# A change to a kernel

A Trainium2 kernel in raw Bass. Each change is traced through the code before it is run; then its result is given, and at the end why.

## The inputs

From the reference program:

~~~python
D_MODEL = 2048
BATCH = 1
SEQ = 128
DEPTH = 2
DEC_BATCH = 1
DEC_SEQ = 128
PAST_LEN = 128
GRID_W = 64
HEAD_DIM = 128
H_A = 6
H_B = 6
KV_B = 2
REP_B = H_B // KV_B
G_C = 4
C_GROUP = 128
W_A = H_A * HEAD_DIM
W_B = H_B * HEAD_DIM
W_C = G_C * C_GROUP
MIX_WIDTH = W_A + W_B + W_C
NA_ROWS = 8
NA_COLS = 16
WIN = 128
BLK = 128
CHUNK = 128
D_FF = -(-8 * D_MODEL // (3 * 256)) * 256
N_MOD = 6
ROPE_BASE = 10000.0
NORM_EPS = 1e-6
ATTN_SCALE = HEAD_DIM ** -0.5
Q_A = 0
K_A = Q_A + W_A
V_A = K_A + W_A
Q_B = V_A + W_A
K_B = Q_B + W_B
V_B = K_B + KV_B * HEAD_DIM
U_C = V_B + KV_B * HEAD_DIM
V_C = U_C + W_C
IN_WIDTH = V_C + W_C
kernel_name = 'hybrid_prefix_diffusion_step'
_drawn_inputs = setup_inputs
def setup_inputs(seed: int = 0) -> dict:
    key = jax.random.key(seed)
    ks = jax.random.split(key, 26)
    def nrm(k, shape, s):
        return jax.random.normal(k, shape, jnp.float32) * s
    D = D_MODEL
    return {
        'x_prompt': nrm(ks[0], (BATCH, SEQ, D), 1.0),
        'x_sample': nrm(ks[1], (DEC_BATCH, DEC_SEQ, D), 1.0),
        'cache_a_k': nrm(ks[2], (DEC_BATCH, DEPTH, H_A, PAST_LEN, HEAD_DIM), 1.0),
        'cache_a_v': nrm(ks[3], (DEC_BATCH, DEPTH, H_A, PAST_LEN, HEAD_DIM), 1.0),
        'cache_b_k': nrm(ks[4], (DEC_BATCH, DEPTH, KV_B, PAST_LEN, HEAD_DIM), 1.0),
        'cache_b_v': nrm(ks[5], (DEC_BATCH, DEPTH, KV_B, PAST_LEN, HEAD_DIM), 1.0),
        'c': nrm(ks[6], (DEC_BATCH, D), 1.0),
        'c_ctx': nrm(ks[7], (D,), 1.0),
        'mod_w': nrm(ks[8], (DEPTH, D, N_MOD * D), 0.5 * D ** -0.5),
        'mod_b': nrm(ks[9], (DEPTH, N_MOD * D), 0.02),
        'norm_mix_pre': 1.0 + nrm(ks[10], (DEPTH, D), 0.05),
        'norm_mix_post': 1.0 + nrm(ks[11], (DEPTH, D), 0.05),
        'norm_ffn_pre': 1.0 + nrm(ks[12], (DEPTH, D), 0.05),
        'norm_ffn_post': 1.0 + nrm(ks[13], (DEPTH, D), 0.05),
        'w_in': nrm(ks[14], (DEPTH, D, IN_WIDTH), D ** -0.5),
        'w_out': nrm(ks[15], (DEPTH, MIX_WIDTH, D), MIX_WIDTH ** -0.5),
        'rpb_a': nrm(ks[16], (DEPTH, H_A, 2 * NA_ROWS - 1, 2 * NA_COLS - 1), 0.3),
        'sink_b': nrm(ks[17], (DEPTH, KV_B, REP_B), 1.0),
        'gmlp_ln_g': 1.0 + nrm(ks[18], (DEPTH, W_C), 0.05),
        'gmlp_ln_b': nrm(ks[19], (DEPTH, W_C), 0.02),
        'gmlp_w': nrm(ks[20], (DEPTH, G_C, CHUNK, CHUNK), CHUNK ** -0.5),
        'gmlp_b': 1.0 + nrm(ks[21], (DEPTH, G_C, CHUNK), 0.1),
        'w_gate': nrm(ks[22], (DEPTH, D, D_FF), D ** -0.5),
        'w_up': nrm(ks[23], (DEPTH, D, D_FF), D ** -0.5),
        'w_down': nrm(ks[24], (DEPTH, D_FF, D), D_FF ** -0.5),
    }
def setup_inputs(seed=0):
    import zlib
    import numpy as np
    out = dict(_drawn_inputs(seed))
    spreads = {}
    factors = {'norm_mix_post': 2.707,
     'norm_ffn_post': 2.92,
     'rpb_a': 5.05,
     'sink_b': 8.0,
     'gmlp_ln_g': 4.256,
     'gmlp_ln_b': 8.0,
     'cache_b_k': 2.89}
    for name, (base, spread) in spreads.items():
        noise = np.random.default_rng([zlib.crc32(name.encode()), seed]).standard_normal(out[name].shape)
        drawn = base * np.exp(spread * noise) if base else spread * noise
        out[name] = __import__('jax').numpy.asarray(drawn.astype(out[name].dtype))
    for name, factor in factors.items():
        out[name] = (out[name] * factor).astype(out[name].dtype)
    return out
~~~

## The kernel

This version passes the check below. Parts that the changes do not touch are left out, as marked.

~~~python
from contextlib import ExitStack
import numpy as np
import concourse.bass as bass
from concourse import mybir
F32 = mybir.dt.float32
F32R = mybir.dt.float32r
ALU = mybir.AluOpType
ACT = mybir.ActivationFunctionType
AX_X = mybir.AxisListType.X
P = 128
D = 2048
KD = D // P
DEPTH = 2
CH = 512
ND = D // CH
NH = 6
# ... lines 17 to 22 left out
FFC = FF // CH
# ... lines 24 to 28 left out
GRID = 64
KB = 2
UNIT = KD // KB
RING = 4
LEAD = 4
IN_ONE = {1: range(0, 4), 5: range(4, 8)}
IN_FIRST, IN_SECOND = {3: range(0, 4)}, {3: range(4, 8)}
LOAD_ONE = {0: [0], 1: [1], 2: [2], 3: [3], 4: [4], 5: [5], 6: [6], 7: [7]}
# ... lines 37 to 43 stand in the diff
        return [(s, b) for b in range(ND) for s in range(2)]
    return [(s, b) for s in range(2) for b in range(ND)]
TURN_AT = {((0,), 2): (2,), ((0,), 6): (3,), ((0,), 12): (4,), ((0,), 14): (5,), ((1,), 2): (6,), ((1,), 6): (7,)}
def scaled_by_act(l, which, i):
# ... lines 48 to 57 stand in the diff
    return g - RING if g - RING not in EXTRA else g - 2 * RING
# ... lines 59 to 77 left out
def dve_op(v, i, s=0):
    return (MOD_DVE.index(v) * MPIECES + i) * 2 + s
def ring_piece(m=None, j=0, v=None, i=0):
    if v is None:
        return m * UNIT + j + MPIECES * sum(d < vector_of(m) for d in MOD_DVE)
# ... lines 83 to 110 stand in the diff
    return m if m < MOD_INIT else vector_tail(vector_of(m))
# ... lines 112 to 122 left out
START_FETCH = {g + 3 + h: (m, js[2 * h:2 * h + 2]) for g, (m, js) in START_MOD.items() for h in range(2)}
# ... lines 124 to 127 left out
class Plan:
# ... lines 129 to 131 left out
        self.at = {}
        self.turn_bank = 0
# ... lines 134 to 161 left out
        self.at[key] = (self.unit, self.mod, dict(self.use))
    def mods(self, n):
        self.mod += n
        self.takes(["M", "T"], n)
# ... lines 166 to 175 left out
    def turn(self):
        self.turn_bank ^= 1
        return self.take(("X0", "X1")[self.turn_bank])
    def acc(self):
        self.acc_bank = (self.acc_bank + 1) % 4
        return self.take(BANKS[self.acc_bank])
    def pre(self, l, which):
        self.mark((l, "pre", which))
        self.at[(l, "pre_uses", which)] = [self.take(f"X{i % 2}") for i in range(2 * ND)]
# ... lines 185 to 206 stand in the diff
    plan = Plan()
# ... lines 208 to 212 left out
    with ExitStack() as ctx:
        def sem(name):
            return ctx.enter_context(nc.semaphore(name))
        def sb(name, shape, dt=F32, at=ctx):
            return at.enter_context(nc.sbuf_tensor(name, shape, dt))
# ... lines 218 to 234 left out
        acc = sb("acc", [P, 2, 2, 2 * CH], F32, ffn)
# ... lines 236 to 248 left out
        bias = sb("bias", [P, NH, P])
        turned_b = sb("turned_b", [P, 8, P])
        prob = sb("prob", [P, 2, NH, 2 * P])
        pt = sb("pt", [P, 12, P])
# ... lines 253 to 257 left out
        edge = sb("edge", [P, P])
# ... lines 259 to 273 left out
        junk = sb("junk", [P, CH])
# ... lines 275 to 281 stand in the diff
        msum = sb("msum", [P, 2])
        clear = sb("clear", [P, len(BANKS)])
        rmax = sb("rmax", [P, 4, NH])
        nmax = sb("nmax", [P, 4, NH])
        den = sb("den", [P, 4, NH])
# ... lines 287 to 290 left out
        PADW = 2 * GRID - 1
# ... lines 292 to 304 left out
        w_used = sem("w_used")
# ... lines 306 to 311 left out
        att_loaded = sem("att_loaded")
# ... lines 313 to 316 left out
        dve_own = sem("dve_own")
# ... lines 318 to 336 left out
        pn_ready = sem("pn_ready")
        vmv_ready = sem("vmv_ready")
        vrstd_ready = sem("vrstd_ready")
        vn_ready = sem("vn_ready")
# ... lines 341 to 344 left out
        def weights(g):
            if g not in EXTRA:
                return whi[:, g % RING], wlo[:, g % RING]
            edge, e = EXTRA[g]
# ... lines 349 to 382 left out
        def z_complete(engine, l):
            for b in ("A0", "A1", "B0", "B1"):
                engine.wait_ge(freed[b], plan.at[(l, "att")][2][b] + 1)
# ... lines 386 to 392 left out
        N_ATT = 12
        block = ctx.enter_context(nc.Block())
        @block.sync
        def _(sp):
# ... lines 397 to 420 left out
            def mod_chunk(m, l, js=range(UNIT), col=None):
                for j in js:
                    q = ring_piece(m, j)
                    if m < MOD_INIT:
                        src = a["mod_w"][l, j * KB * P:(j + 1) * KB * P, col * CH:(col + 1) * CH]
                        mod_room(q)
                        sp.dma_start(mraw[:, q % RING], src.rearrange("(t p) n -> p t n", p=P)).then_inc(
                            mraw_landed[q % RING], 16)
                    else:
                        lv, v = divmod(vector_of(m), 6)
                        mod_piece(q, lv, ND * (m % ND) + j // 2, v * D + j % 2 * KB * CH)
# ... lines 432 to 442 left out
            def start_load(q):
                _, c, j = start_piece(q)
# ... lines 445 to 451 left out
            for q in range(LEAD, ND * QUARTER):
                start_load(q)
                if q in START_FETCH:
                    m, js = START_FETCH[q]
                    mod_chunk(m, 0, js, start_chunk(m))
            for q in range(ND * QUARTER, ND * QUARTER + LEAD + 1):
                if q in START_FETCH:
                    m, js = START_FETCH[q]
                    mod_chunk(m, 0, js)
            for l in range(DEPTH):
                if l:
                    u, _, _ = plan.at[(l, "win")]
                    w = a["w_in"][l]
                    both(u, w, 0, js=range(LEAD, UNIT))
                    for i in range(1, W_INC):
                        both(i + u, w, i * CH)
                u, m, _ = plan.at[(l, "out")]
                w = a["w_out"][l]
# ... lines 470 to 481 stand in the diff
                    u, _, _ = plan.at[(l, "up", g)]
                    both(u, a["w_gate"][l], c0 * CH, js=range(0 if g else LEAD, UNIT))
# ... lines 484 to 487 left out
                    u, m, _ = plan.at[(l, "down", g)]
# ... lines 489 to 504 left out
        def _(pool):
            own = [0]
            def link(ins):
                own[0] += 1
                ins.then_inc(pool_own, 1)
                pool.wait_ge(pool_own, own[0])
# ... lines 511 to 536 left out
            def gate_store(l, which):
                i = 2 * l + which
                bk, n = plan.at[(l, "gate_use", which)]
                pool.wait_ge(freed[bk], n + 2)
                pool.dma_start(gate_rows[i], gate_t[:]).then_inc(gate_stored, 16)
                pool.wait_ge(gate_stored, 16 * (i + 1))
# ... lines 543 to 556 left out
            for l in range(DEPTH):
                pool.wait_ge(xt_ready, xt_count(l, 0))
                pool.wait_ge(w_used, (plan.at[(l, "win")][0] + 4) * UNIT)
# ... lines 560 to 567 left out
                for qr in range(2):
                    for kr in range(2):
                        first = (l * NH * 3 + kr - qr + 1) * PADW + GRID - 1
# ... lines 571 to 579 left out
                pool.tensor_tensor(turned_b[:], zb, rope[:, 0:1, :].broadcast_to([P, 8, P]), ALU.mult).then_inc(pool_own, 1)
                for i in range(2):
                    for j in range(2):
                        ins = pool.tensor_tensor(c5[:, j::2, i, :], z5[:, j::2, 1 - i, :],
                                                 sn[:, j:j + 1, i, :].broadcast_to([P, 8, 32]), ALU.mult)
# ... lines 585 to 587 left out
                pool.tensor_tensor(turned_b[:], turned_b[:], crossed, ALU.add).then_inc(rope_ready, 1)
# ... lines 589 to 601 stand in the diff
                gate_load(l, 0)
                edge_powers(l, 0)
                gate_store(l, 1)
                pool.wait_ge(w_used, plan.at[(l, "down", 2)][0] * UNIT)
# ... lines 606 to 608 left out
        def _(pe):
            def free(b, i):
                pe.wait_ge(freed[b], i + 1)
            def read(b, i):
                pe.wait_ge(freed[b], i + 2)
            def dense(u, pair, i, hi, lo, nk=KD, ph=0, ready=None, m=None, behind={}, first=0, last=0):
# ... lines 615 to 617 left out
                for js in (range(first), range(first, n - last), range(n - last, n)):
                    together = js.start == first and js.stop == n - last
                    for streams in [(0, 1)] if together else [(0,), (1,)]:
                        for j in js:
# ... lines 622 to 632 left out
                            mm.then_inc(w_used, 1)
# ... lines 634 to 656 left out
            def start():
# ... lines 658 to 663 left out
                for q in range(ND * QUARTER):
# ... lines 665 to 676 left out
                    mm.then_inc(w_used, 1)
# ... lines 678 to 707 left out
            def mod_tail(m):
                if not mod_ends(m):
                    return
                if m == MOD_INIT + ND - 1:
                    pe.wait_ge(rsel4_ready, 1)
                    pe.wait_ge(ones_ready, 1)
                vector_turn(mod_tail_of(m), rsel if m < MOD_INIT else rsel4)
# ... lines 715 to 722 left out
            def turn(b, i, tiles):
                free(b, i)
                for n, t in enumerate(tiles):
                    mm = pe.transpose(bank[b][:, n * P:(n + 1) * P], t, ident[:])
                mm.then_inc(filled[b], 1)
# ... lines 728 to 757 left out
            def attention(l):
                got = {}
                for step, banks, m in plan.at[(l, "attention")]:
# ... lines 761 to 775 stand in the diff
                                         for h in range(4 * b, 4 * b + 4)])
                    elif kind == "turn_ck":
                        b = step[1]
                        pe.wait_ge(att_loaded, 16 * N_ATT * (l + 1))
                        turn(*banks[0], [ck[:, h, :] for h in range(4 * b, 4 * b + 4)])
                    elif kind == "turn_ws":
                        pe.wait_ge(att_loaded, 16 * N_ATT * (l + 1))
                        turn(*banks[0], [ws[:, g, :] for g in range(GC)])
                    elif kind == "score":
                        n = step[1]
                        s, ty = divmod(n, 2)
                        for b, i in [got[("turn", s, j)][0] for j in range(5)] + [got[("turn_ck", j)][0] for j in range(2 * s)]:
                            read(b, i)
                        for (b, i), heads in zip(banks, score_banks(n)):
                            free(b, i)
                            for j, h in enumerate(heads):
                                q, k, c = (h, 6 + h, h) if ty == 0 else (12 + h, 18 + h // 3, 6 + h // 3)
                                o = j * P * (1 + s)
                                mm = pe.matmul(bank[b][:, o:o + P], qkt[:, q, :], qkt[:, k, :], start=True, stop=True)
                                if s:
# ... lines 796 to 812 stand in the diff
                                col = V_A + h * P if ty == 0 else V_B + (h // 3) * P
                                vs = [z[:, s, col:col + P]] + s * [cv[:, kv, :]]
                                for w, v in enumerate(vs):
                                    mm = pe.matmul(bank[b][:, j * P:(j + 1) * P], v, pt[:, h * (1 + s) + w, :],
# ... lines 817 to 842 left out
            for l in range(DEPTH):
                u, _, use = plan.at[(l, "win")]
# ... lines 845 to 847 left out
                if l:
                    pair(0, pre(l, 0))
                    for i in range(1, W_INC // 2):
                        pair(i)
# ... lines 852 to 869 stand in the diff
                for g, (c0, n) in enumerate(GROUPS):
                    u, _, use = plan.at[(l, "up", g)]
# ... lines 872 to 891 left out
                    u, _, use2 = plan.at[(l, "down", g)]
# ... lines 893 to 897 left out
        def ahead(split, u, ph=0, pieces=UNIT):
            for j in range(pieces):
                split(u, ph + LEAD + j)
# ... lines 901 to 903 left out
        def _(act):
            n_sq = [0]
            n_hi = [0]
            def split(u, ph):
# ... lines 908 to 912 left out
                if u * UNIT + ph in MOD_ROW:
                    v = MOD_ROW[u * UNIT + ph]
                    act.wait_ge(acc_read, MOD_DVE.index(v) + 1)
# ... lines 916 to 918 left out
            def square(src, dst):
# ... lines 920 to 922 left out
                act.activation(junk[:], src, ACT.Square, accum_out=dst).then_inc(sq_ready, 1)
# ... lines 924 to 926 left out
            def mod_row(i):
                if not mod_ends(i):
                    return
                act.wait_ge(mod_used, i * UNIT + UNIT)
                row(mod_tail_of(i))
# ... lines 932 to 935 left out
            def pre_scale(l, which, i):
# ... lines 937 to 942 left out
                if b > 1:
                    act.wait_ge(xt_ready, xt_count(l, which) - 8 + order.index((s, b - 2)) + 1)
# ... lines 945 to 976 left out
            def turnover(l, which, u, ph, pieces, use, split):
# ... lines 978 to 982 left out
                def last_square(s):
# ... lines 984 to 986 left out
                    if s:
                        act.wait_ge(w_used, u * UNIT + ph + pieces)
# ... lines 989 to 994 left out
                ahead = ph + pieces + LEAD
# ... lines 996 to 1015 left out
            def start():
# ... lines 1017 to 1028 left out
                mod_row(MOD_INIT + ND - 1)
            def attention(l):
# ... lines 1031 to 1041 stand in the diff
                        j = step[-1] if kind != "turn_ws" else 0
# ... lines 1043 to 1049 stand in the diff
                        act.wait_ge(nm_ready, 4 * l + n + 1)
                        for (b, i), heads in zip(banks, score_banks(n)):
                            for j, h in enumerate(heads):
                                dst = prob[:, n % 2, h, 0:w]
                                src = dst if n == 2 else bank[b][:, j * w:(j + 1) * w]
                                ins = act.activation(dst, src, ACT.Exp, bias=nmax[:, n, h:h + 1],
                                                     scale=1.0 if n == 2 else SCALE, accum_out=den[:, n, h:h + 1])
                            if n != 2:
                                ins.then_inc(freed[b], 1)
# ... lines 1059 to 1078 stand in the diff
                        high(xt_hi[:, 12:16, s * P:(s + 1) * P], four(bank[b][:]))
# ... lines 1080 to 1091 left out
            for l in range(DEPTH):
                u, _, _ = plan.at[(l, "win")]
                if l:
                    ahead(split, u, LEAD, UNIT - LEAD)
                    for i in range(1, W_INC):
                        ahead(split, i + u)
# ... lines 1098 to 1110 stand in the diff
                for g, (c0, n) in enumerate(GROUPS):
                    u, _, use = plan.at[(l, "up", g)]
                    def silu(u, i, first=False):
                        act.wait_ge(w_used, u * UNIT + UNIT)
# ... lines 1115 to 1133 left out
                    u, _, use2 = plan.at[(l, "down", g)]
                    for i in range(ND):
                        if n == 4:
                            ahead(split, u + i)
                            act.wait_ge(w_used, (u + i + 1) * UNIT)
                        else:
# ... lines 1140 to 1143 left out
                            act.wait_ge(w_used, u * UNIT + 2 * n * (i + 1))
# ... lines 1145 to 1152 left out
        def _(dve):
            own = [0]
            n_hi = [0]
            def link(ins):
                own[0] += 1
                ins.then_inc(dve_own, 1)
                dve.wait_ge(dve_own, own[0])
# ... lines 1160 to 1171 left out
            def accumulate(v, i):
# ... lines 1173 to 1176 left out
                if i == 0 and MOD_DVE.index(v):
                    dve.wait_ge(acc_read, MOD_DVE.index(v))
                for s in range(2):
# ... lines 1180 to 1183 left out
                    else:
                        dve.wait_ge(acc_step, dve_op(v, i, s) - 1)
                        ins = dve.scalar_tensor_tensor(out=to, in0=w, scalar=c, in1=to, op0=ALU.mult, op1=ALU.add)
# ... lines 1187 to 1189 left out
            def mod_cols(i, col=None):
                if not mod_ends(i):
                    return
                if i >= MOD_INIT:
                    return vector_cols(vector_of(i))
                dve.wait_ge(filled["T"], mod_tail_of(i) + 1)
                dve.tensor_copy(modt[:, col * 8:col * 8 + 8], bank["T"][:, 0:8]).then_inc(freed["T"], 1)
# ... lines 1197 to 1209 left out
            def norm_vectors(l, which, ks=slice(0, KD), m=None):
                v = 3 * which
                dve.wait_ge(freed["T"], (m or mod_done(l, v + 1)) + 1)
                link(dve.tensor_tensor(scal[:, ks], mod_t(l, v + 1)[:, ks], mod_b(l, v + 1)[:, ks], ALU.add))
                dve.tensor_tensor(shift[:, ks], mod_t(l, v)[:, ks], mod_b(l, v)[:, ks], ALU.add)
                dve.scalar_tensor_tensor(out=scal[:, ks], in0=scal[:, ks], scalar=1.0, in1=vec(2 * which, l)[:, ks],
                                         op0=ALU.add, op1=ALU.mult).then_inc(vec_ready, 1)
# ... lines 1217 to 1239 left out
            def turnover(l, which, u, ph, pieces, split):
# ... lines 1241 to 1252 left out
                def add(s, ns=range(ND)):
# ... lines 1254 to 1257 left out
                ahead = ph + pieces + LEAD
# ... lines 1259 to 1304 left out
            def start():
# ... lines 1306 to 1313 left out
                for q in range(ND * QUARTER):
                    n, c, _ = start_piece(q)
# ... lines 1316 to 1325 left out
            def read_part(n, c, q):
                dve.wait_ge(w_used, q + 1)
                for s in range(2):
                    b = f"{'AB'[(W_INC * n + c) % 2]}{s}"
                    t = z[:, s, c * CH:(c + 1) * CH]
                    if n:
                        dve.tensor_tensor(t, t, bank[b][:], ALU.add).then_inc(freed[b], 1)
                    else:
                        dve.tensor_scalar(t, bank[b][:], 1.0, None, ALU.mult).then_inc(freed[b], 1)
            def read_out(u, col, pair, used=None):
                dve.wait_ge(w_used, used or u * UNIT + UNIT)
                for s in range(2):
                    dve.tensor_scalar(z[:, s, bass.ds(col, CH)], bank[f"{pair}{s}"][:], 1.0, None,
                                      ALU.mult).then_inc(freed[f"{pair}{s}"], 1)
            def gate_vector(l, which):
                v = 3 * which + 2
                dve.wait_ge(freed["T"], mod_done(l, v) + 1)
                by_k = gatev[:].rearrange("p s k -> p k s")
                link(dve.tensor_tensor(by_k, mod_t(l, v), mod_b(l, v), ALU.add))
                dve.tensor_tensor(by_k, by_k, vec(2 * which + 1, l), ALU.mult).then_inc(gate_ready, 1)
# ... lines 1346 to 1351 left out
            def gated(l, which, n, s=None, n_sq=None):
                if n == 0:
                    dve.wait_ge(gate_loaded, 16 * 2 * (2 * l + which + 1))
                c = slice(n * CH, (n + 1) * CH)
                for i in range(2) if s is None else [s]:
                    dve.wait_ge(sq_ready, n_sq or sq_count(l, which) + 2 * n + i + 1)
                    if which:
                        ins = dve.tensor_tensor(f[:, i, c], f[:, i, c], gate_ffn[:, i, c], ALU.mult)
                    else:
                        b = f"{'AB'[n % 2]}{i}"
                        ins = dve.tensor_tensor(f[:, i, c], bank[b][:], gate_mix[:, i, c], ALU.mult)
                        ins.then_inc(freed[b], 1)
                        dve.wait_ge(freed[b], plan.at[(l, "out")][2][b] + n // 2 + 2)
# ... lines 1365 to 1377 stand in the diff
                        b, i = banks[0]
                        dst = {"turn": qkt, "turn_ck": ckt, "turn_ws": wst}[kind]
                        j = step[-1] if kind != "turn_ws" else 0
# ... lines 1381 to 1387 stand in the diff
                        for (b, i), heads in zip(banks, score_banks(n)):
                            fill_of(b, i)
                            k = len(heads)
# ... lines 1391 to 1403 left out
                        if ty:
                            link(dve.scalar_tensor_tensor(out=nmax[:, n, :], in0=rmax[:, n, :], scalar=-SCALE,
                                                          in1=nsink[:], op0=ALU.mult, op1=ALU.min))
                            dve.tensor_tensor(esink[:, n, :], nmax[:, n, :], sink[:], ALU.add).then_inc(nm_ready, 1)
                        else:
                            dve.tensor_scalar(nmax[:, n, :], rmax[:, n, :], -1.0 if n == 2 else -SCALE, None,
                                              ALU.mult).then_inc(nm_ready, 1)
                    elif kind == "soft":
                        n = step[1]
                        s, ty = divmod(n, 2)
                        w = P * (1 + s)
                        dve.wait_ge(exp_ready, 4 * l + n + 1)
                        if ty:
                            link(dve.tensor_tensor(den[:, n, :], den[:, n, :], esink[:, n, :], ALU.add))
                        link(dve.reciprocal(den[:, n, :], den[:, n, :]))
# ... lines 1419 to 1433 stand in the diff
                            low(xt_lo[t], four(bank[b][:])[:, 0:k, :], xt_hi[t], freed[b])
                    elif kind == "norm_v":
# ... lines 1436 to 1438 left out
                        link(dve.bn_stats(vstat[:, s, :], v))
                        link(dve.bn_aggr(vmv[:, s, :], vstat[:, s, :]))
                        dve.tensor_scalar(vmv[:, s, 1:2], vmv[:, s, 1:2], EPS, None, ALU.add).then_inc(vmv_ready, 1)
                        dve.wait_ge(vrstd_ready, 2 * l + s + 1)
# ... lines 1443 to 1449 stand in the diff
                        for g in range(GC):
                            ug = z[:, s, U_C + g * P:U_C + (g + 1) * P]
                            c = 3 * P + 2 * KD + l * GC + g
# ... lines 1453 to 1459 stand in the diff
                        low(xt_lo[t], four(bank[b][:]), xt_hi[t], freed[b])
# ... lines 1461 to 1467 left out
            for b in BANKS:
                dve.memset(clear[:, BANKS.index(b):BANKS.index(b) + 1], 0.0).then_inc(freed[b], 1)
# ... lines 1470 to 1486 left out
            for l in range(DEPTH):
                u, _, use = plan.at[(l, "win")]
                def pair(i):
                    ahead(split, i * 2 + u, 0 if i else LEAD, UNIT if i else UNIT - LEAD)
                    read_out(i * 2 + u, i * 2 * CH, "A")
                    ahead(split, i * 2 + (u + 1))
                    read_out(i * 2 + (u + 1), i * 2 * CH + CH, "B")
# ... lines 1494 to 1512 stand in the diff
                    def multiply(u, i):
                        dve.wait_ge(w_used, u * UNIT + UNIT)
                        dve.wait_ge(filled["X1"], i + use["X1"])
                        for s in range(2):
                            dve.wait_ge(freed[f"A{s}"], i + (use[f"A{s}"] + 2))
                            dve.tensor_tensor(hid[:, s, :], sil[:, s, :], bank[f"B{s}"][:],
                                              ALU.mult).then_inc(freed[f"B{s}"], 1)
                    def hidden_low(i, first):
                        for s in range(2):
                            dve.wait_ge(ht_hi_ready, i * 2 + (first + s + 1))
# ... lines 1523 to 1525 left out
                    first = 2 * (FFC * l + c0)
# ... lines 1527 to 1539 left out
                    u, _, use2 = plan.at[(l, "down", g)]
                    for i in range(ND):
                        if n == 4:
                            ahead(split, u + i)
                            dve.wait_ge(w_used, (u + i + 1) * UNIT)
                        else:
# ... lines 1546 to 1554 left out
                            dve.wait_ge(w_used, u * UNIT + 2 * n * (i + 1))
                        for s in range(2):
                            b = f"{'AB'[i % 2]}{s}"
                            if g:
                                c = slice(i * CH, (i + 1) * CH)
                                dve.tensor_tensor(f[:, s, c], f[:, s, c], bank[b][:], ALU.add).then_inc(freed[b], 1)
# ... lines 1561 to 1598 left out
~~~

## The check

Each version is built for the chip and then run in the instruction-level simulator with its race detector on. The run must end, and the outputs must be finite and agree with the reference within bounds. A version can fail by a data race, a semaphore race, a deadlock, NaN or inf, wrong values, a read of memory that it has not written, or a refusal by the build. The simulator fills memory that was never written with NaN and refuses most reads of bytes that still belong to an earlier tile.

## Change 1, to the kernel above

~~~diff
--- before.py
+++ after.py
@@ -37,7 +37,7 @@
 LOAD_FIRST, LOAD_SECOND = ({0: [j], 2: [j + 1], 4: [j + 2], 6: [j + 3]} for j in (0, 4))
 MOD_INIT = 2 * ND
 MOD_WIN = W_INC // 2
-MOD_OUT = [ND // 2, 0]
+MOD_OUT = [ND, 0]
 APART = 4
 def turn_order(l, which):
     if l == which == 0:
@@ -48,10 +48,11 @@
     return i % 2 == 1 if l == which == 0 else i != 2
 def edge_of(l, which):
     return 2 * l + which
-OUT_MODS = {3: (-1, range(4, 8)), 8: (0, range(0, 4)), 13: (0, range(4, 8)), 18: (1, range(0, 4)), 24: (1, range(4, 8))}
-OUT_FETCH = {4: (-1, (4, 5)), 5: (-1, (6, 7)), 11: (0, (0, 1)), 12: (0, (2, 3)), 16: (0, (4, 5)), 17: (0, (6, 7)),
-             21: (1, (0, 1)), 22: (1, (2, 3)), 26: (1, (4, 5)), 27: (1, (6, 7))}
-OUT_TAIL = 25
+OUT_MODS = [{2: (-1, range(4, 8))}, {2: (-1, range(4, 8))}]
+OUT_MODS[0].update({q: (h // 2, range(4 * (h % 2), 4 * (h % 2) + 4)) for h, q in enumerate((5, 8, 11, 13, 16, 19, 21, 24))})
+OUT_FETCH = [{q + 3 + h: (mi, js[2 * h:2 * h + 2]) for q, (mi, js) in mods.items() if mi >= 0 for h in range(2)}
+             for mods in OUT_MODS]
+OUT_ENDS = [{2: -1, 24: ND - 1}, {2: -1}]
 EDGE_PIECE = [104, 368, 472]
 EXTRA = {g + e: (edge, e) for edge, g in enumerate(EDGE_PIECE) for e in range(RING)}
 def last_use(g):
@@ -83,28 +84,19 @@
     return MOD_INIT * UNIT + MPIECES * (v - 2) + i
 def vector_of(m):
     return 0 if m < MOD_INIT else MOD_PE[(m - MOD_INIT) // ND]
-GELU_BEFORE = [("turn_ck", 1), ("turn", 1, 1)]
 BANKS = ["A0", "A1", "B0", "B1", "M", "X0", "X1", "T"]
-def attention_steps(l):
-    def mods(*parts):
-        return [(f"mod_{p}",) for p in parts]
-    if l:
-        s = mods("first") + [("turn", 0, b) for b in range(5)] + mods("second")
-        s += [("score", 0), ("gate",), ("turn_ws",), ("turn_ck", 0), ("turn_ck", 1), ("score", 1)]
-        s += [("turn", 1, b) for b in range(3)] + [("soft", 0)] + mods("first")
-        s += [("norm_v", 0), ("turn", 1, 3), ("turn", 1, 4), ("value", 0), ("soft", 1), ("score", 2), ("norm_v", 1)]
-        s += mods("second") + [("value", 1), ("score", 3)] + mods("first")
-        s += [("soft", 2), ("gate_c", 0), ("gate_c", 1)] + mods("second")
-        s += [("value", 2), ("soft", 3), ("turn_c", 0), ("turn_c", 1)] + mods("first")
-        return s + [("value", 3)] + mods("second")
-    s = mods("first") + [("turn", 0, b) for b in range(5)] + mods("second")
-    s += [("score", 0), ("gate",), ("turn_ws",), ("turn_ck", 0), ("turn_ck", 1)] + mods("tail", "first")
-    s += [("score", 1)] + [("turn", 1, b) for b in range(3)] + [("soft", 0)] + mods("second")
-    s += [("norm_v", 0), ("turn", 1, 3), ("turn", 1, 4), ("value", 0), ("soft", 1)] + mods("tail", "first")
-    s += [("score", 2), ("norm_v", 1)] + mods("second") + [("value", 1)] + mods("tail", "first")
-    s += [("score", 3)] + mods("second") + [("soft", 2), ("gate_c", 0), ("gate_c", 1)] + mods("tail", "first")
-    s += [("value", 2), ("soft", 3), ("turn_c", 0), ("turn_c", 1)] + mods("second")
-    return s + [("value", 3)] + mods("tail", "first")
+def attention_steps():
+    first, second = ("mod_first",), ("mod_second",)
+    s = [first, ("z",), ("gelu", 0), ("turn", 0, 1), ("turn", 0, 3), ("turn", 0, 0), ("turn", 0, 2), ("turn", 0, 4), ("gelu", 1)]
+    s += [("turn_ck", 0), ("turn_ck", 1), ("score", 0), second, ("top", 0), ("exp", 0), ("bias",), ("sinks",), ("turn", 1, 2)]
+    s += [("turn_ws",), ("score", 1), ("top", 1), ("turn", 1, 4), ("turn", 1, 1), ("turn", 1, 3), ("exp", 1), ("soft", 0)]
+    s += [("turn", 1, 0), ("turn_p", 0), first, ("soft", 1), ("mix", 0), ("norm_v", 0), ("keep", 0), ("turn_p", 1)]
+    s += [("score", 2), ("top", 2), second, ("mix", 1), ("keep", 1), ("exp", 2), ("score", 3), ("top", 3), ("soft", 2)]
+    s += [("gate_c", 0), ("exp", 3), ("gate",), first, ("lift", 0), ("turn_p", 2), ("mix", 2), ("norm_v", 1), ("soft", 3)]
+    s += [second, ("turn_p", 3), ("turn_c", 0), ("keep", 2), ("keep_c", 0), ("gate_c", 1), ("mix", 3), ("lift", 1)]
+    s += [("turn_c", 1), first, ("keep", 3), ("keep_c", 1)]
+    return s
+BANKS_OF = {"top": "score", "exp": "score", "keep": "mix", "lift": "gate_c", "keep_c": "turn_c"}
 def mod_ends(m):
     return m < MOD_INIT or m % ND == ND - 1
 def mod_tail_of(m):
@@ -185,22 +177,28 @@
     def gate(self, l, which):
         self.at[(l, "gate_use", which)] = self.take("X1")
     def attention(self, l):
-        uses = []
-        for step in attention_steps(l):
+        uses, got = [], {}
+        self.turn_bank = 0
+        for step in attention_steps():
             mine = self.mod
             banks = []
             if step[0] in ("turn", "turn_ck", "turn_ws", "turn_c"):
                 banks = [self.turn()]
+            elif step[0] == "turn_p":
+                banks = [self.turn() for _ in range(2 if step[1] < 2 else 3)]
             elif step[0] == "score":
                 banks = [self.acc() for _ in score_banks(step[1])]
-            elif step[0] == "value":
-                banks = [self.turn() for _ in range(2 if step[1] < 2 else 3)] + [self.acc() for _ in range(2)]
+            elif step[0] == "mix":
+                banks = [self.acc() for _ in range(2)]
             elif step[0] == "gate_c":
                 banks = [self.acc()]
             elif step[0] == "gate":
                 self.gate(l, 0)
             elif step[0] == "mod_first":
                 self.mods(1)
+            elif step[0] in BANKS_OF:
+                banks = got[(BANKS_OF[step[0]],) + step[1:]]
+            got[step] = banks
             uses.append((step, banks, mine if step[0] == "mod_first" else mine - 1))
         self.at[(l, "attention")] = uses
 def build_program(nc, a):
@@ -275,7 +273,7 @@
         vrows = four(z[:, 0, 0:4 * P])
         late = prob[:, 1].rearrange("p h c -> p (h c)").rearrange("p (t c) -> p t c", c=P)
         ck, ws = late[:, 0:8, :], late[:, 8:12, :]
-        crossed, ln_b = pt[:, 0:8, :], pt[:, 8:12, :].rearrange("p t c -> p (t c)")
+        crossed, ln_b = pt[:, 0:8, :], junk[:]
         wst = sb("wst", [P, GC, P])
         sink = sb("sink", [P, NH])
         nsink = sb("nsink", [P, NH])
@@ -470,12 +468,12 @@
                 first_unit(u, w, 0)
                 for step, _, m_att in plan.at[(l, "attention")]:
                     if step[0] == "mod_first":
-                        mod_chunk(m_att, l, range(UNIT // 2 if l == 0 and m_att == m - 1 else UNIT))
+                        mod_chunk(m_att, l)
                 for q in range(LEAD, ND * UNIT):
                     i, j = divmod(q, UNIT)
                     both(u + i, w, i * CH, js=[j])
-                    if l == 0 and q in OUT_FETCH:
-                        mi, js = OUT_FETCH[q]
+                    if q in OUT_FETCH[l]:
+                        mi, js = OUT_FETCH[l][q]
                         mod_chunk(m + mi, l, js)
                 first_unit(plan.at[(l, "up", 0)][0], a["w_gate"][l], 0)
                 for g, (c0, n) in enumerate(GROUPS):
@@ -589,13 +587,13 @@
                 for dst, col, n in ((a["out_2"], K_A, NH), (a["out_3"], V_A, NH), (a["out_4"], K_B, KVB), (a["out_5"], V_B, KVB)):
                     pool.dma_start(dst[0, l].rearrange("h t d -> t h d"),
                                    z[:, 0, col:col + n * P].rearrange("p (h c) -> p h c", c=P)).then_inc(kv_stored, 16)
-                gate_store(l, 0)
                 for s in range(2):
                     power(vmv[:, s, 1:2], vrstd[:, s:s + 1], vmv_ready, 2 * l + s + 1, vrstd_ready)
+                gate_store(l, 0)
                 pool.wait_ge(kv_stored, 16 * 4 * (l + 1))
                 for step, banks, _ in plan.at[(l, "attention")]:
-                    if step in (("value", 0), ("value", 1)):
-                        for b, i in banks[-2:]:
+                    if step in (("mix", 0), ("mix", 1)):
+                        for b, i in banks:
                             pool.wait_ge(filled[b], plan.fill[(b, i)])
                     elif step == ("turn_c", 0):
                         pool.wait_ge(filled[banks[0][0]], plan.fill[banks[0]])
@@ -761,15 +759,13 @@
                     kind = step[0]
                     if kind in ("mod_first", "mod_second"):
                         mod(m, range(UNIT // 2) if kind == "mod_first" else range(UNIT // 2, UNIT))
-                    elif kind == "mod_tail":
-                        mod_tail(m)
                     elif kind == "gate":
                         gates(l, 0)
+                    elif kind == "z":
+                        z_complete(pe, l)
                     elif kind == "turn":
                         s, b = step[1:]
-                        if s == b == 0:
-                            z_complete(pe, l)
-                        if s == 1 and b == 3:
+                        if s == 1 and b >= 3:
                             pe.wait_ge(rope_ready, l + 1)
                         turn(*banks[0], [z[:, s, h * P:(h + 1) * P] if h < 12 else
                                          turned_b[:, h - 12, :] if s else z[:, 0, Q_B + (h - 12) * P:Q_B + (h - 11) * P]
@@ -796,17 +792,18 @@
                                     mm = pe.matmul(bank[b][:, o + P:o + 2 * P], qkt[:, q, :], ckt[:, c, :],
                                                    start=True, stop=True)
                             mm.then_inc(filled[b], 1)
-                    elif kind == "value":
+                    elif kind == "turn_p":
+                        n = step[1]
+                        pe.wait_ge(pn_ready, 4 * l + n + 1)
+                        blocks = [prob[:, n % 2, h, w * P:(w + 1) * P] for h in range(NH) for w in range(1 + n // 2)]
+                        for j, (b, i) in enumerate(banks):
+                            turn(b, i, blocks[4 * j:4 * j + 4])
+                    elif kind == "mix":
                         n = step[1]
                         s, ty = divmod(n, 2)
-                        pe.wait_ge(pn_ready, 4 * l + n + 1)
-                        blocks = [prob[:, n % 2, h, w * P:(w + 1) * P] for h in range(NH) for w in range(1 + s)]
-                        turns, outs = banks[:-2], banks[-2:]
-                        for j, (b, i) in enumerate(turns):
-                            turn(b, i, blocks[4 * j:4 * j + 4])
-                        for b, i in turns:
+                        for b, i in got[("turn_p", n)]:
                             read(b, i)
-                        for (b, i), heads in zip(outs, (range(0, 4), range(4, 6))):
+                        for (b, i), heads in zip(banks, (range(0, 4), range(4, 6))):
                             free(b, i)
                             for j, h in enumerate(heads):
                                 kv = h if ty == 0 else 6 + h // 3
@@ -852,18 +849,20 @@
                     dense(u + W_INC - 1, "A", use["A0"] + W_INC // 2, xt_hi, xt_lo)
                 got = attention(l)
                 u, m, use = plan.at[(l, "out")]
-                for step, banks in got.items():
-                    if step[0] in ("value", "turn_c"):
-                        for b, i in banks[-2:]:
-                            read(b, i)
+                mixed = {0: [("mix", 0), ("mix", 2)], NH: [("mix", 1), ("mix", 3)], 2 * NH: [("turn_c", 0), ("turn_c", 1)]}
                 for i in range(ND):
-                    at = {q % UNIT: mj for q, mj in OUT_MODS.items() if l == 0 and q // UNIT == i}
+                    at = {q % UNIT: mj for q, mj in OUT_MODS[l].items() if q // UNIT == i}
+                    ends = {q % UNIT + 2: mi for q, mi in OUT_ENDS[l].items() if q // UNIT == i}
                     def burst(k, streams):
                         if k % KB == 0 and k // KB - 1 in at:
                             mi, js = at[k // KB - 1]
                             mod(m + mi, js)
-                        if i == ND - 1 and k == KB * (OUT_TAIL % UNIT + 1):
-                            mod_tail(m + MOD_OUT[l] - 1)
+                        if k % KB == 0 and k // KB in ends:
+                            mod_tail(m + ends[k // KB])
+                        if i == 0 and k in mixed:
+                            for step in mixed[k]:
+                                for b, n in got[step]:
+                                    read(b, n)
                     dense(i + u, "AB"[i % 2], i // 2 + use["AB"[i % 2] + "0"], xt_hi, xt_lo, ready=burst,
                           last=APART if i == ND - 1 else 0)
                 ready = pre(l, 1)
@@ -1031,11 +1030,9 @@
                 z_complete(act, l)
                 for step, banks, m in plan.at[(l, "attention")]:
                     kind = step[0]
-                    if step in GELU_BEFORE:
-                        s = GELU_BEFORE.index(step)
+                    if kind == "gelu":
+                        s = step[1]
                         act.activation(z[:, s, U_C:W_IN], z[:, s, U_C:W_IN], ACT.Gelu_apprx_tanh).then_inc(gelu_ready, 1)
-                    if kind == "mod_second" and m < plan.at[(l, "out")][1] + MOD_OUT[l] - 1:
-                        mod_row(m)
                     elif kind in ("turn", "turn_ck", "turn_ws"):
                         b, i = banks[0]
                         dst = {"turn": qkt, "turn_ck": ckt, "turn_ws": wst}[kind]
@@ -1043,7 +1040,7 @@
                         if b == "X0":
                             fill_of(b, i)
                             act.copy(dst[:, 4 * j:4 * j + 4, :], four(bank[b][:])).then_inc(freed[b], 1)
-                    elif kind == "score":
+                    elif kind == "exp":
                         n = step[1]
                         s, ty = divmod(n, 2)
                         w = P * (1 + s)
@@ -1059,20 +1056,20 @@
                         if ty:
                             ins = act.activation(esink[:, n, :], esink[:, n, :], ACT.Exp)
                         ins.then_inc(exp_ready, 1) if ty or n == 2 else exp_last(n)
-                    elif kind == "value":
-                        n = step[1]
-                        s, ty = divmod(n, 2)
-                        for j, (b, i) in enumerate(banks[:-2]):
+                    elif kind == "turn_p":
+                        for j, (b, i) in enumerate(banks):
                             if b == "X0":
                                 fill_of(b, i)
-                                k = min(4, NH * (1 + s) - 4 * j)
+                                k = min(4, NH * (1 + step[1] // 2) - 4 * j)
                                 act.copy(pt[:, 4 * j:4 * j + k, :], four(bank[b][:])[:, 0:k, :]).then_inc(freed[b], 1)
-                        for (b, i), heads in zip(banks[-2:], (range(0, 4), range(4, 6))):
+                    elif kind == "keep":
+                        s, ty = divmod(step[1], 2)
+                        for (b, i), heads in zip(banks, (range(0, 4), range(4, 6))):
                             fill_of(b, i)
                             k = len(heads)
                             k0 = ty * NH + heads[0]
                             high(xt_hi[:, k0:k0 + k, s * P:(s + 1) * P], four(bank[b][:])[:, 0:k, :])
-                    elif kind == "turn_c":
+                    elif kind == "keep_c":
                         s = step[1]
                         b, i = banks[0]
                         fill_of(b, i)
@@ -1098,13 +1095,13 @@
                 attention(l)
                 u, m, use = plan.at[(l, "out")]
                 for i in range(ND):
+                    for j in range(UNIT - (i == ND - 1)):
+                        ahead(split, u + i, j, 1)
+                        if i * UNIT + j in OUT_ENDS[l]:
+                            mod_row(m + OUT_ENDS[l][i * UNIT + j])
                     if i == ND - 1:
-                        ahead(split, u + i, 0, 1)
-                        mod_row(m + MOD_OUT[l] - 1)
-                        ahead(split, u + i, 1, UNIT - 2)
                         turnover(l, 0, u + i, 0, UNIT, use, split)
                         break
-                    ahead(split, u + i)
                     act.wait_ge(w_used, (u + i + 1) * UNIT)
                     for s in range(2):
                         square(bank[f"{'AB'[i % 2]}{s}"][:], ssq[:, s, i:i + 1])
@@ -1365,13 +1362,15 @@
                 if which:
                     link(ins)
             def attention(l):
-                dve.wait_ge(att_loaded, 16 * N_ATT * (l + 1))
-                dve.tensor_tensor(bias[:], bias[:], edge[:].unsqueeze(1).broadcast_to([P, NH, P]), ALU.add)
-                link(dve.tensor_scalar(nsink[:], sink[:], -1.0, None, ALU.mult))
                 for step, banks, m in plan.at[(l, "attention")]:
                     kind = step[0]
-                    if kind == "mod_tail":
-                        mod_cols(m)
+                    if kind == "sinks":
+                        link(dve.tensor_scalar(nsink[:], sink[:], -1.0, None, ALU.mult))
+                    elif kind == "bias":
+                        dve.wait_ge(att_loaded, 16 * N_ATT * (l + 1))
+                        dve.tensor_tensor(bias[:], bias[:], edge[:].unsqueeze(1).broadcast_to([P, NH, P]), ALU.add)
+                        if l == 0:
+                            gate_vector(l, 0)
                     elif kind == "gate":
                         gates(l, 0)
                     elif kind in ("turn", "turn_ck", "turn_ws"):
@@ -1381,7 +1380,7 @@
                         if b == "X1":
                             fill_of(b, i)
                             dve.tensor_copy(dst[:, 4 * j:4 * j + 4, :], four(bank[b][:])).then_inc(freed[b], 1)
-                    elif kind == "score":
+                    elif kind == "top":
                         n = step[1]
                         s, ty = divmod(n, 2)
                         w = P * (1 + s)
@@ -1419,15 +1418,15 @@
                         pr = prob[:, n % 2, :, 0:w]
                         dve.tensor_tensor(pr, pr, den[:, n, :].unsqueeze(2).broadcast_to([P, NH, w]),
                                           ALU.mult).then_inc(pn_ready, 1)
-                    elif kind == "value":
-                        n = step[1]
-                        s, ty = divmod(n, 2)
-                        for j, (b, i) in enumerate(banks[:-2]):
+                    elif kind == "turn_p":
+                        for j, (b, i) in enumerate(banks):
                             if b == "X1":
                                 fill_of(b, i)
-                                k = min(4, NH * (1 + s) - 4 * j)
+                                k = min(4, NH * (1 + step[1] // 2) - 4 * j)
                                 dve.tensor_copy(pt[:, 4 * j:4 * j + k, :], four(bank[b][:])[:, 0:k, :]).then_inc(freed[b], 1)
-                        for (b, i), heads in zip(banks[-2:], (range(0, 4), range(4, 6))):
+                    elif kind == "keep":
+                        s, ty = divmod(step[1], 2)
+                        for (b, i), heads in zip(banks, (range(0, 4), range(4, 6))):
                             k = len(heads)
                             k0 = ty * NH + heads[0]
                             t = (slice(None), slice(k0, k0 + k), slice(s * P, (s + 1) * P))
@@ -1443,7 +1442,7 @@
                         link(dve.tensor_scalar(v, v, vmv[:, s, 0:1], vrstd[:, s:s + 1], ALU.subtract, ALU.mult))
                         link(dve.tensor_tensor(v, v, ln_g[:], ALU.mult))
                         dve.tensor_tensor(v, v, ln_b, ALU.add).then_inc(vn_ready, 1)
-                    elif kind == "gate_c":
+                    elif kind == "lift":
                         s = step[1]
                         b, i = banks[0]
                         fill_of(b, i)
@@ -1453,7 +1452,7 @@
                             ins = dve.scalar_tensor_tensor(out=ug, in0=bank[b][:, g * P:(g + 1) * P],
                                                            scalar=vcols[:, c:c + 1], in1=ug, op0=ALU.add, op1=ALU.mult)
                         ins.then_inc(freed[b], 1)
-                    elif kind == "turn_c":
+                    elif kind == "keep_c":
                         s = step[1]
                         b, i = banks[0]
                         t = (slice(None), slice(12, 16), slice(s * P, (s + 1) * P))
@@ -1494,19 +1493,22 @@
                 if l:
                     for i in range(W_INC // 2):
                         pair(i)
+                        if i == 1:
+                            gate_vector(l, 0)
                     ahead(split, u + W_INC - 1)
                     read_out(u + W_INC - 1, (W_INC - 1) * CH, "A")
-                gate_vector(l, 0)
                 attention(l)
                 u, m, use = plan.at[(l, "out")]
-                for i in range(ND - 1):
-                    ahead(split, u + i)
-                    dve.wait_ge(w_used, (u + i + 1) * UNIT)
-                    gated(l, 0, i)
-                ahead(split, u + ND - 1, 0, 2)
-                mod_cols(m + MOD_OUT[l] - 1)
-                norm_vectors(l, 1)
-                ahead(split, u + ND - 1, 2, UNIT - 3)
+                for i in range(ND):
+                    for j in range(UNIT - (i == ND - 1)):
+                        ahead(split, u + i, j, 1)
+                        if i * UNIT + j - 1 in OUT_ENDS[l]:
+                            mod_cols(m + OUT_ENDS[l][i * UNIT + j - 1])
+                        if (i, j) == (ND - 1, 1):
+                            norm_vectors(l, 1)
+                    if i < ND - 1:
+                        dve.wait_ge(w_used, (u + i + 1) * UNIT)
+                        gated(l, 0, i)
                 turnover(l, 0, u + ND - 1, 0, UNIT, split)
                 for g, (c0, n) in enumerate(GROUPS):
                     u, _, use = plan.at[(l, "up", g)]
~~~

### Trace

1. Hunks in order.
- `MOD_OUT` becomes `[ND, 0]`. `OUT_MODS`, `OUT_FETCH` and the new `OUT_ENDS` become per layer.
- `attention_steps()` is one list with new kinds z, gelu, top, exp, keep, lift, keep_c, turn_p, mix, bias and sinks.
- `Plan.attention` resets `turn_bank` and passes banks on through `BANKS_OF`.
- `ln_b` moves from `pt[:, 8:12]` to `junk`.
- SP fetches the whole of every attention mod.
- Pool moves `gate_store` behind both `power` calls.
- PE, ACT and DVE branches are split. `gate_vector`, the bias add and the `att_loaded` wait move, and the out loop's tails are re-placed.

2. Mod counts. The old layer 0 list had six `first` parts plus two out mods, which is 8. The new list has four plus `MOD_OUT[0]` = 4, again 8. Layer 1 has 4 + 0 before and after. With `MOD_INIT` = 8 and a start that ends at mod 11 (`mod_row(MOD_INIT + ND - 1)`), layer 0 attention holds 12..15 and out holds 16..19. So m = 16, and the ends m-1 = 15 and m+3 = 19 both satisfy `m % ND == ND - 1`.

3. Do all bursts fire on PE? The test is `k // KB - 1 in at`, so q%8 = 7 would be lost. The q values are 2, 5, 8, 11, 13, 16, 19, 21, 24, with residues 2, 5, 0, 3, 5, 0, 3, 5, 0. None is 7. The tail for q=2 has key 4, so k=8, after the mod half at k=6 and before mod 16 at k=12. The tail for q=24 has key 2, so k=4, after the half at k=2. In the last unit `last=APART` separates streams only from k=8 on, so neither fires twice.

4. Do ACT and DVE meet those tails? ACT splits with j=2 (piece 6), then runs `mod_row(15)`. That needs the mod at k=6, which PE reaches after piece 2. DVE splits piece 7 at j=3, needing piece 3 used, then `mod_cols` waits for T, which PE fills at k=8 before piece 4. At the end, j=0 gives `mod_row(19)`, j=1 gives `mod_cols(19)`, and `norm_vectors(l, 1)` follows. The last unit runs 7 splits, as before (1+6 on ACT, 2+5 on DVE). No cycle.

5. SP. The last attention mod's pieces 4..7 need room from its pieces 0..3, used at the final `first`. That step depends on weights and mods already issued, and `first_unit` has queued out pieces 0..3. The fetches for q=5 come at 8 and 9, for q=24 at 27 and 28, the same distances as the old entry 8 → 11, 12. Raw piece q+4 needs the split of q, which PE has already consumed. This does not stall.

6. X banks. From `turn_bank = 0` the sequence is (0,1) X1, (0,3) X0, (0,0) X1, (0,2) X0, (0,4) X1, ck X0 and X1, (1,2) X0, ws X1, (1,4) X0, (1,1) X1, (1,3) X0, (1,0) X1. Then turn_p 0 and 1 take X0,X1 each, gate X1, turn_p 2 X0,X1,X0, turn_p 3 X1,X0,X1, turn_c X0 and X1. ACT and DVE walk the same list, so each bank's uses are drained in issue order. The repeated X0 in turn_p 2 is released by ACT's first copy.

7. Accumulators, calling the first bank 0: score0 0,1; score1 2,3; mix0 0,1; score2 2,3,0; mix1 1,2; score3 3,0,1; gate_c0 2; mix2 3,0; gate_c1 1; mix3 2,3. The tightest reuse is score 3 on bank 1: it needs keep 1, and DVE has keep 1 before top 3. mix 3 needs lift 0 and keep 2, both ahead of it on DVE. The total is 20, a multiple of four.

8. Is `qkt` overwritten early? Blocks 0..2 serve score 0, blocks 3 and 4 serve score 1. (1,2) follows score 0; (1,4) and (1,3) follow score 1; (1,1) and (1,0) are later. The Trainium skill's TensorE page states that matmuls complete in program order, so `filled` from the later transpose covers the earlier reads. Score 2 waits for all five `("turn", 1, j)` banks and both ck banks.

9. `prob[:, 1]` holds ck and ws until exp 1, which depends on top 1 and score 1, behind turn_ck and turn_ws on PE. Top 2 writes slot 0 behind score 2, itself behind turn_p 0; exp 3 follows score 3, behind turn_p 1. `pt` is refilled by turn_p n+1 only after mix n. Rope scratch `pt[:, 0:8]` precedes turn_p 0 because PE waits `rope_ready` at (1,4), the new `b >= 3`.

10. `ln_b` in `junk`. Norm_v 1 now follows turn_p 2, which fills all 12 `pt` blocks, so the old place would have failed; 512 columns fit `[P, CH]`. ACT's `square` writes junk. Earlier squares feed `xt_ready`, on which pool waits before the layer's loads. Later ones wait for out's `w_used`, which sits behind gate_c 1 and norm_v 1. The exact DMA line and any other user of junk are left out.

11. DVE's `att_loaded` wait moves to bias. Before it, DVE does turn copies and top 0. N=0 is type 0 with no cached keys, and its exp reads the bank unbiased, so neither bias nor nsink is needed yet. Sinks precedes top 1; bias precedes top 2 and norm_v 0.

12. `gate_vector`. In layer 0, vector 2 ends in start, and the gate step is later. In layer 1 it moves up to after pair 1; could its T copy come later in the win? DVE's `pair` prints only splits and read_outs, with no `mod_cols`. The body of split is left out, so no later copy is shown.

13. Pool. Leaving `gate_store` first would make power 0 wait for gate, which sits behind norm_v 0 on DVE. The new order has power 0, then power 1 at norm_v 1, then the store. DVE needs no gate store of the same layer before that, and the gate use on X1 is freed by DVE before norm_v 1. `gate_load` still follows mix 0, mix 1 and turn_c 0.

14. Out reads. The removed wait covered the last two banks of each value step and the turn_c banks; `mixed` restores it at k=0 (mix 0, 2), 6 (mix 1, 3) and 12 (turn_c), matching `k0 = ty * NH` and 12:16. `high` and `low` run keep 0, 1, 2, keep_c 0, keep 3, keep_c 1 on both engines, so counts agree. PE's `z` waits before its first turn, and ACT's gelus follow `z_complete(act, l)`.

15. Weighing. No certain fault was found. The riskiest new access is `ln_b` in `junk`, closed by the `xt_ready` wait before and the norm_v → gate_c → `w_used` chain after. The remaining doubt is layer 1's earlier `gate_vector` and the hidden uses of junk. The forecast is a pass.

Verdict before the run: it passes the check (chance of passing: 77 in 100).

### Result

The version passed the check. It also gave the right result on a Trainium2 chip.

## Why change 1 passed

A near version failed with a data race:

~~~text
RaceCondition: Single-core race (core 0)
READ(pt) without proper synchronization with prior op WRITE(pt) which is Activation instruction #161, but this READ is only synchronized with Activation instructions through #152.
Prior Instruction I-14656 : ACT TensorCopy wait:S[filled_X0]>=15 out=[dt.float32@pt_set+1024:[[1536, 128], [1, 512]]] in=[dt.float32@bank_X0_set:[[512, 128], [1, 512]]]  update:S[freed_X0]++1
Current Instruction I-17907 : DVE TensorTensor wait:S[dve_own]>=27 out=[dt.float32@z_set+8704:[[9216, 128], [1, 512]]] in=[dt.float32@z_set+8704:[[9216, 128], [1, 512]], dt.float32@pt_set+1024:[[1536, 128], [1, 512]]] op=AluOpType.add  update:S[vn_ready]++1
~~~

From that version to this one:

~~~diff
--- before.py
+++ after.py
@@ -274,5 +274,5 @@
         late = prob[:, 1].rearrange("p h c -> p (h c)").rearrange("p (t c) -> p t c", c=P)
         ck, ws = late[:, 0:8, :], late[:, 8:12, :]
-        crossed, ln_b = pt[:, 0:8, :], pt[:, 8:12, :].rearrange("p t c -> p (t c)")
+        crossed, ln_b = pt[:, 0:8, :], junk[:]
         wst = sb("wst", [P, GC, P])
         sink = sb("sink", [P, NH])
~~~

The easiest place to break was the home of `ln_b`. The new list puts `("norm_v", 1)` after `("turn_p", 2)`, whose three banks X0, X1, X0 fill all twelve blocks of `pt`. The near version kept `ln_b` in `pt[:, 8:12, :]`.

The message names the pair. The ACT copy writes `pt_set+1024`, which is blocks 8 to 11 (8 × 128), from `bank_X0`. Only the third bank of `turn_p` 2 fits, since the third bank of `turn_p` 3 is X1. The DVE add reads those bytes with `z_set+8704` = 4608 + 4096, the V_C columns of s = 1, so it is `norm_v` 1. The read is ordered only through ACT instruction #152, before #161. The message's rule is that a read must be synchronized with the prior write.

`ln_b = junk[:]` removes the overlap. The printed writer of `junk` is `square`. Out-projection squares wait for `w_used`, behind `gate_c` 1 on PE, which is taken to use the normalized v; its PE branch, with any wait on `vn_ready`, is left out. The load of `ln_b` is left out too.

In the kernel before the change, `norm_v` 1 preceded `soft` 2 on DVE, and `pn_ready` held back the transposes of `value` 2 and 3, whose copies overwrite blocks 8 to 11 of `pt`.

The trace in hindsight. The forecast was right. Step 10 decided it: it saw that `norm_v` 1 now follows `turn_p` 2, that the old place would have failed, and that `junk` holds 512 columns. The near version's race confirms it. 

Several steps rested on left-out lines: step 5 on `mod_room`, step 7 on `score_banks`, step 10 on the DMA into `junk` and on the wait of `gate_c`, and step 12 on `mod_done` ("vector 2 ends in start") and on the body of `split`.

The passes in the simulator and on the chip settle both open doubts of step 15, the earlier `gate_vector` in layer 1 and unseen uses of `junk`, for this program. Step 13's claim about leaving `gate_store` first was not run.

To carry over. When a step list is reordered, check every operand that borrows a scratch buffer: its last read must still be ordered before the buffer's next fill by another engine, or the operand must move to a buffer whose writers are ordered around it.
